# A change to a kernel

A Trainium2 kernel in raw Bass. Each change is traced through the code before it is run; then its result is given, and at the end why.

## The inputs

From the reference program:

~~~python
D_MODEL = 2048
BATCH = 1
SEQ = 512
DEPTH = 1
DEC_BATCH = 1
DEC_SEQ = 64
PAST_LEN = 512
CHUNK = 64
HEAD_DIM = 64
N_HEADS_A = D_MODEL // (2 * HEAD_DIM)
N_KV_A = max(1, N_HEADS_A // 8)
Q_PER_KV = N_HEADS_A // N_KV_A
N_HEADS_B = D_MODEL // (2 * HEAD_DIM)
WINDOW = 128
WIN_CHUNKS = WINDOW // CHUNK
ROPE_THETA = 10000.0
D_FF = 4 * D_MODEL
D_PLE = 256
Q_BLOCK = 128
LN_EPS = 1e-5
ATTN_SCALE = HEAD_DIM ** -0.5
D_A = N_HEADS_A * HEAD_DIM
D_KV_A = N_KV_A * HEAD_DIM
D_B = N_HEADS_B * HEAD_DIM
D_MIX = D_A + D_B
D_IN = D_A + 2 * D_KV_A + 3 * D_B + N_HEADS_B
SPLITS = (D_A, D_A + D_KV_A, D_A + 2 * D_KV_A, D_A + 2 * D_KV_A + D_B,
          D_A + 2 * D_KV_A + 2 * D_B, D_A + 2 * D_KV_A + 3 * D_B)
DEEPNORM_ALPHA = (2.0 * DEPTH) ** 0.25
DEEPNORM_BETA = (8.0 * DEPTH) ** -0.25
kernel_name = "hybrid_swa_sink_fox_stream_step"
_drawn_inputs = setup_inputs
def setup_inputs(seed: int = 0) -> dict:
    key = jax.random.key(seed)
    ks = jax.random.split(key, 24)
    n = jax.random.normal
    f32 = jnp.float32
    swa_len = min(WINDOW, PAST_LEN)
    return {
        "x_prompt": n(ks[0], (BATCH, SEQ, D_MODEL), f32),
        "x_sample": n(ks[1], (DEC_BATCH, DEC_SEQ, D_MODEL), f32),
        "p_prompt": n(ks[2], (DEPTH, BATCH, SEQ, D_PLE), f32),
        "p_sample": n(ks[3], (DEPTH, DEC_BATCH, DEC_SEQ, D_PLE), f32),
        "cache_swa_k": n(ks[4], (DEPTH, DEC_BATCH, swa_len, N_KV_A, HEAD_DIM), f32),
        "cache_swa_v": n(ks[5], (DEPTH, DEC_BATCH, swa_len, N_KV_A, HEAD_DIM), f32),
        "cache_fox_k": n(ks[6], (DEPTH, DEC_BATCH, PAST_LEN, N_HEADS_B, HEAD_DIM), f32),
        "cache_fox_v": n(ks[7], (DEPTH, DEC_BATCH, PAST_LEN, N_HEADS_B, HEAD_DIM), f32),
        "cache_fox_logf": jax.nn.log_sigmoid(3.0 + n(ks[8], (DEPTH, DEC_BATCH, PAST_LEN, N_HEADS_B), f32)),
        "ln0_g": 1.0 + 0.02 * n(ks[9], (D_MODEL,), f32),
        "ln0_b": 0.02 * n(ks[10], (D_MODEL,), f32),
        "w_in": n(ks[11], (DEPTH, D_MODEL, D_IN), f32) * D_MODEL ** -0.5,
        "b_f": 3.0 + 0.5 * n(ks[12], (DEPTH, N_HEADS_B), f32),
        "sinks": n(ks[13], (DEPTH, N_HEADS_A), f32),
        "w_o": n(ks[14], (DEPTH, D_MIX, D_MODEL), f32) * (D_MIX ** -0.5 * DEEPNORM_BETA),
        "ln1_g": 1.0 + 0.02 * n(ks[15], (DEPTH, D_MODEL), f32),
        "ln1_b": 0.02 * n(ks[16], (DEPTH, D_MODEL), f32),
        "w_up": n(ks[17], (DEPTH, D_MODEL, D_FF), f32) * D_MODEL ** -0.5,
        "w_down": n(ks[18], (DEPTH, D_FF, D_MODEL), f32) * (D_FF ** -0.5 * DEEPNORM_BETA),
        "ln2_g": 1.0 + 0.02 * n(ks[19], (DEPTH, D_MODEL), f32),
        "ln2_b": 0.02 * n(ks[20], (DEPTH, D_MODEL), f32),
        "w_pg": n(ks[21], (DEPTH, D_MODEL, D_MODEL), f32) * D_MODEL ** -0.5,
        "b_pg": 0.02 * n(ks[22], (DEPTH, D_MODEL), f32),
        "w_pe": n(ks[23], (DEPTH, D_PLE, D_MODEL), f32) * D_PLE ** -0.5,
    }
def setup_inputs(seed=0):
    import zlib
    import numpy as np
    out = dict(_drawn_inputs(seed))
    spreads = {}
    factors = {'cache_fox_logf': 64.0,
     'ln0_g': 2.766,
     'sinks': 44.536,
     'ln1_g': 2.931,
     'ln1_b': 3.098,
     'ln2_g': 9.548,
     'ln2_b': 9.408,
     'b_pg': 64.0,
     'cache_fox_k': 3.13,
     'cache_fox_v': 4.035,
     'ln0_b': 4.527}
    for name, (base, spread) in spreads.items():
        noise = np.random.default_rng([zlib.crc32(name.encode()), seed]).standard_normal(out[name].shape)
        drawn = base * np.exp(spread * noise) if base else spread * noise
        out[name] = __import__('jax').numpy.asarray(drawn.astype(out[name].dtype))
    for name, factor in factors.items():
        out[name] = (out[name] * factor).astype(out[name].dtype)
    return out
~~~

## The kernel

This version passes the check below. Parts that the changes do not touch are left out, as marked.

~~~python
import concourse.bass as bass
from concourse import mybir
from contextlib import ExitStack
D = 2048
PROMPT, SAMPLE = 512, 64
TOK = PROMPT + SAMPLE
HALF = TOK // 2
KT = D // 128
PAST = 512
WIN = 128
PAD = 16
PAIRS = 8
FF_BLOCKS = 16
EPS = 1e-5
ALPHA = 2.0 ** 0.25
SCALE = 0.125
NEG = -(2.0 ** 100)
RING = 4
U_KV = 0
U_QA = U_KV + 6
U_FOX = U_QA + 2 * PAIRS
U_O = U_FOX + 6 * PAIRS
U_MLP = U_O + 2 * KT
U_PE = U_MLP + 12
U_PG = U_PE + 4
UNITS = U_PG + 2 * KT
STREAMED = 16 * FF_BLOCKS - 12
T_KV = 0
T_QA = T_KV + 3
T_FOX = T_QA + PAIRS
T_O = T_FOX + 3 * PAIRS
T_MLP = T_O + KT
T_PE = T_MLP + 6
T_PG = T_PE + KT
IN_MISC = {T_KV: 1024, T_KV + 1: 0, T_MLP + 2: 0, T_MLP + 3: 1024, T_PG + 2: 0, T_PG + 3: 1024}
FF_PAIRS = 2 * FF_BLOCKS
FIRST_PAIR = 3
UPS = FF_PAIRS - FIRST_PAIR
CHUNKS = 8
DOWNS = 4 * CHUNKS
BATCHES = UPS + DOWNS
P1, P2, P6, P5, P7, P3, P4 = range(7)
ORDER = (P1, P2, P6, P5, P7, P3, P4)
EDGE_UP = (P1, P2, P3, P6, P5, P7, P4)
FIRST_DOWN = (P1, P2, P3, P4, P6, P5, P7)
PRODUCTS = 7 * BATCHES
SOURCE = {P1: 0, P2: 1, P6: 0, P5: 2, P7: 2, P3: 1, P4: 3}
SAVED = {P1: 0, P2: 1, P3: 2, P6: 3, P5: 4, P7: 5, P4: 6}
REGION = {P1: 1, P2: 3, P3: 0, P4: 2, P6: 4, P5: 5, P7: 6}
LATE = FF_PAIRS - 2
TEMP = {P6: 0, P5: 1, P7: 2, P4: 3}
LAST_UP = 7 * UPS
def ring_slot(u):
    return u % RING if u < U_PE else (u + 3) % RING
def ring_turn(u):
    return u // RING + 1 if u < U_PE else (U_PE - ring_slot(u) + RING - 1) // RING + (u - U_PE) // RING + 1
def edge(n):
    return n == UPS - 1
def order(n):
    return EDGE_UP if edge(n) else FIRST_DOWN if n == UPS else ORDER
def batch_of(g):
    return g // 7, order(g // 7)[g % 7]
def place(n, s):
    return 7 * n + order(n).index(s)
def sums_needed(n, s):
    if edge(n) or n == UPS:
        return {P5: 1, P6: 2, P3: 3, P7: 4}.get(s, 0)
    return {P5: 1, P6: 2, P7: 3, P3: 4}.get(s, 0)
STEPS = 10
SLOTS = STEPS + 4
SWA_FIRST = 15
SWA_SLOTS = {c: c - SWA_FIRST for c in range(SWA_FIRST, SWA_FIRST + SLOTS + 1)}
SPLIT_AT = (11, 13)
# ... lines 74 to 79 stand in the diff
F_SUM = F_G + TOK
F_ALL = TOK + PAST
F_HI = F_X
F_LO = F_HI + F_ALL
F_NHI = F_LO + F_ALL
F_NLO = F_SUM + F_ALL
F_C = F_NLO + F_ALL
F_ONE = F_C + PAST
N_CONSTS = 9
CACHE_COL = TOK
P_COLS = PAST + SAMPLE
SINK_A, SINK_B = 1, 258
LAST_SLOTS = {4: [0], 5: [1, 2], **{c: [c - 3] for c in range(6, 13)}, 13: [10, 11], 14: [12, 13]}
LAST_READY = 10
def lin(const, i, step):
    return const if i is None else i * step + const
class Chain:
    def __init__(self, eng, sem):
        self.eng, self.sem, self.n, self.i, self.step, self.start = eng, sem, 0, None, 0, 0
    def add(self, ins):
        ins.then_inc(self.sem, 1)
        self.n += 1
        return ins
    def wait(self, back=0):
        self.eng.wait_ge(self.sem, lin(self.n - back, self.i, self.step))
    def enter(self, i, step):
        self.i, self.step, self.start = i, step, self.n
    def leave(self, count):
        assert self.n - self.start == self.step, (self.n - self.start, self.step)
        self.n, self.i = self.start + self.step * count, None
class Ahead:
    def __init__(self, split):
        self.split, self.next, self.limit = split, 0, U_PE
    def upto(self, u, i=None, du=0):
        while self.next <= min(u, self.limit - 1):
            self.split(self.next, i, du)
            self.next += 1
    def leave(self, count, du):
        self.next += du * (count - 1)
def feature_tile(tensor, kt):
    if isinstance(kt, int):
        return tensor[:, kt, :]
    return tensor[:, bass.ds(kt, 1), :].rearrange("p o t -> p (o t)")
def halves(ap):
    return ap.rearrange("p (a b) -> p a b", a=2)
def freed(n):
    return n % 2, n // 2 + 2
LEAD = 8
ROWS_0 = ((0, 128), (128, 128), (256, 128), (384, 128), (512, 64))
ROWS_1 = ((0, 128), (128, 128), (256, 32), (288, 128), (416, 128), (544, 32))
LN_PARTS = ((0, ROWS_0, 0, 3), (0, ROWS_0, 3, 5), (1, ROWS_1, 0, 3), (1, ROWS_1, 3, 6), (2, ROWS_0, 0, 5))
def ln_tokens(p):
    L, rows, a, b = LN_PARTS[p]
    return rows[a][0], rows[b - 1][0] + rows[b - 1][1]
def half_order():
    return [(c, 0) for c in range(LEAD)] + [(c, 1) for c in range(LEAD)] + [(c, None) for c in range(LEAD, KT)]
def half_unit(u, c, h):
    if h == 0:
        return u + min(1 + c // 2, 3)
    return u + 1 + c // 2 if h is None else u + 4 if c == LEAD - 2 else u
def tokens_of(h):
    return slice(0, TOK) if h is None else slice(HALF * h, HALF * h + HALF)
def step_of(s):
    return (s % 2, s // 2)
def span(kind, j):
    head, qt = step_of(j)
    if kind == "swa":
        keys = 128 if qt == 0 else 256 if qt < 4 else WIN + SAMPLE
        return 512 * (j % 2) + (SINK_A if head == 0 else SINK_B - keys), 1 + keys
    return (512 * (j % 2), 128 * (qt + 1)) if qt < 4 else (0, PAST + SAMPLE)
def turn_width(kind, qt):
    if kind == "swa":
        return 128 if qt == 0 else 256 if qt < 4 else 128
    return 128 * (qt + 1) if qt < 4 else 5 * SAMPLE
def build(nc, t):
    f32, f32r = mybir.dt.float32, mybir.dt.float32r
    ACT, ALU = mybir.ActivationFunctionType, mybir.AluOpType
    AX = mybir.AxisListType.X
    outer = ExitStack()
    with outer:
        def sb(name, shape, dt=f32, scope=outer):
            return scope.enter_context(nc.sbuf_tensor(name, shape, dt))
        def sem(name):
            return outer.enter_context(nc.semaphore(name))
        ident_r = sb("ident_r", [128, 128], f32r)
        ident = ident_r.bitcast(f32)
        mean_w = sb("mean_w", [128, 1])
        cols = sb("cols", [128, 7 * KT])
        stat = sb("stat", [128, 3, 3])
        mv = sb("mv", [128, 6, 2])
        lnv = sb("lnv", [128, 6, 6])
        sb("pad", [128, PAD])
        ring = ExitStack()
        w_raw = sb("w_raw", [128, RING, 1024], f32, ring)
        w_hi = sb("w_hi", [128, RING, 1024], f32r, ring)
# ... lines 175 to 184 stand in the diff
        stage_r = sb("stage_r", [128, 7, HALF], f32r, spare)
        spare.close()
        ring.close()
        raw = [[sb(f"raw0_{q}", [128, 1024]) for q in range(4)], [None] * 4]
        o_hi, o_lo = [None] * 3, [None] * 3
        for part, o in (("hi", o_hi), ("lo", o_lo)):
            o[2] = sb(f"o_{part}2", [128, 1024], f32r)
            raw[1][0 if part == "hi" else 1] = sb("raw1_0" if part == "hi" else "raw1_1", [128, 1024])
            o[0] = sb(f"o_{part}0", [128, 1024], f32r)
            o[1] = sb(f"o_{part}1", [128, 1024], f32r)
        for q in (2, 3):
            raw[1][q] = sb(f"raw1_{q}", [128, 1024])
        lower = ExitStack()
        dop = sb("dop", [128, 7, 2, 8, HALF], f32r, lower)
        acc = sb("acc", [128, KT, TOK], f32, lower)
        lower.close()
        x_hi = sb("x_hi", [128, KT, TOK], f32r, lower)
        x_lo = sb("x_lo", [128, KT, TOK], f32r, lower)
        early = ExitStack()
        st = sb("st", [128, 2, TOK], f32, early)
        SH, WK = st[:, 0, :], st[:, 1, :]
        tri_r = sb("tri_r", [128, 128], f32r, early)
        tri_f = sb("tri_f", [128, 128], f32, early)
        swa = ExitStack()
        sums = sb("sums", [128, 2, TOK], f32, swa)
        S1, S2 = sums[:, 0, :], sums[:, 1, :]
        swa.close()
        sq1 = sb("sq1", [128, 2, TOK], f32r, swa)
        win_r = sb("win_r", [128, 256], f32r, swa)
        sinks = sb("sinks", [128, 2 * PAIRS], f32, swa)
# ... lines 215 to 220 stand in the diff
        ident_f = sb("ident_f", [128, 128], f32, swa)
        bst0 = sb("bst0", [128, 5, 24], f32, swa)
        bf = sb("bf", [16, 1], f32, swa)
        z_t = sb("z_t", [128, TOK], f32, swa)
        rot = sb("rot", [128, TOK], f32, swa)
        rot2 = sb("rot2", [128, TOK], f32, swa)
        k_rot = sb("k_rot", [128, TOK], f32, swa)
        va_t = sb("va_t", [128, TOK], f32, swa)
        ck_t = sb("ck_t", [128, WIN], f32, swa)
        cv_t = sb("cv_t", [128, WIN], f32, swa)
        swa.close()
        fox = ExitStack()
        fq1 = sb("fq1", [128, 2, TOK], f32r, fox)
# ... lines 234 to 239 stand in the diff
        fk1 = sb("fk1", [128, 2, TOK], f32r, fox)
        fk2 = sb("fk2", [128, 2, TOK], f32r, fox)
        fc1 = sb("fc1", [128, 2, PAST], f32r, fox)
        fc2 = sb("fc2", [128, 2, PAST], f32r, fox)
        fox.close()
        early.close()
        mlp = ExitStack()
        t_f = sb("t_f", [128, 8, 4, 2, HALF], f32, mlp)
        mlp.close()
        t_r = sb("t_r", [128, 8, 4, 2, HALF], f32r, mlp)
        c_blk = sb("c_blk", [128, 4, HALF], f32, mlp)
        f_blk = sb("f_blk", [128, 8, HALF], f32, mlp)
        c_two = sb("c_two", [128, 4, HALF], f32, mlp)
        mlp.close()
        sb("t_below", [128, 8, 4, 2, HALF], f32, mlp)
        sb("c_below", [128, 4, HALF], f32, mlp)
        f_blk_r = sb("f_blk_r", [128, 8, HALF], f32r, mlp)
        mlp.close()
        late = ExitStack()
        early_p = ExitStack()
        p_hi = sb("p_hi", [128, 2, TOK], f32r, late)
        pe_a = sb("pe_a", [128, 2, TOK], f32, late)
        p_lo = sb("p_lo", [128, 2, TOK], f32r, late)
        pe_b = sb("pe_b", [128, 2, TOK], f32, late)
        p_raw = sb("p_raw", [128, 2, TOK], f32, early_p)
        early_p.close()
        ln2_rows = sb("ln2_rows", [128, 2, TOK], f32, late)
        pe_c = sb("pe_c", [128, KT - 4, TOK], f32, late)
        bst2 = sb("bst2", [128, 5, 24], f32, late)
        late.close()
        lower.close()
        MEANS = (S1, ln1_rows[:, 0, :], ln2_rows[:, 0, :])
        ROOTS = (SH, ln1_rows[:, 1, :], ln2_rows[:, 1, :])
        def pe_out(k):
            return pe_a[:, k, :] if k < 2 else pe_b[:, k - 2, :] if k < 4 else pe_c[:, k - 4, :]
        hid_saved_at = nc.dram_tensor("hid_operands", [7, 128, 2, FF_PAIRS, HALF], f32, kind="Internal").ap()
        h_at = nc.dram_tensor("h_rows", [128, KT, TOK], f32, kind="Internal").ap()
        tiles_ps = [outer.enter_context(nc.psum_tensor(f"tile{k}", [128, 2, 512], f32)) for k in range(2)]
        misc = outer.enter_context(nc.psum_tensor("misc", [128, 2048], f32))
        scores_ps, turn_ps, out_ps = misc[:, 0:1024], misc[:, 1024:1536], misc[:, 1536:2048]
        def misc_halves(first):
            return misc[:, first:first + 1024].rearrange("p (a b) -> p a b", a=2)[:, :, 0:HALF]
        def stat_bank(i):
            k = i % 8 if i < 12 else (5, 7, 1, 3)[i % 4]
            return tiles_ps[k // 2][:, k % 2, :] if k < 4 else misc[:, 512 * (k - 4):512 * (k - 4) + 512]
        def stat_group(i):
            return (i // 3, i % 3) if i < 12 else ((i - 12) // 2, 3 + i % 2)
        def stat_before(i):
            return i - 8 if i < 12 else (5, 7, 9, 11)[i - 12] if i < 16 else i - 4
        def ln_bank(p, what):
            if p == 4:
                return misc[:, 1024 * what:1024 * what + TOK]
            a, b = ln_tokens(p)
            first = (1024, 0)[what] + 512 * (p % 2)
            return misc[:, first:first + b - a]
        def tile_ps(n):
            return misc_halves(IN_MISC[n]) if n in IN_MISC else tiles_ps[n % 2][:, :, 0:HALF]
        x_landed = [[sem(f"x_landed{k}_{h}") for k in range(4)] for h in range(2)]
        consts, cols_landed = sem("consts"), sem("cols_landed")
        settled = sem("settled")
        w_landed = [sem(f"w_landed{k}") for k in range(RING)]
        w_hi_done = sem("w_hi_done")
        w_split = sem("w_split")
        units_begun = sem("units_begun")
        tile_done = sem("tile_done")
        tile_free = [sem(f"tile_free{k}") for k in range(2)]
        masks = sem("masks")
        zeroed_p, zeroed_v = sem("zeroed_p"), sem("zeroed_v")
# ... lines 308 to 329 left out
        turned = sem("turned")
        turn_out = sem("turn_out")
        weighed = sem("weighed")
# ... lines 333 to 363 left out
        def sink_col(pair, head, i, dp):
            if i is None:
                return sinks[:, 2 * pair + head:2 * pair + head + 1].to_broadcast([128, 2])
            return sinks[:, bass.ds(i * (2 * dp) + (2 * pair + head), 1)].to_broadcast([128, 2])
        def sink_places(head):
            at = (SINK_A, SINK_B)[head]
# ... lines 370 to 459 left out
        def _(pe):
# ... lines 461 to 494 left out
            def half_quad(n, u, L, x_gen, widths=(128,) * 4, between=None):
# ... lines 496 to 498 left out
                for c, h in half_order():
# ... lines 500 to 509 left out
                    for j, width in enumerate(widths):
                        at = 512 * (c % 2) + 128 * j
                        ins = products(tile_ps(n + j)[0:width], w_hi[:, slot, at:at + width], w_lo[:, slot, at:at + width],
# ... lines 513 to 516 left out
            def quad(n, u, x_gen, widths=(128,) * 4):
# ... lines 518 to 520 left out
                for c in range(KT):
# ... lines 522 to 525 left out
                    for j, width in enumerate(widths):
                        at = 512 * (c % 2) + 128 * j
                        ins = products(tile_ps(n + j)[0:width], w_hi[:, slot, at:at + width], w_lo[:, slot, at:at + width],
# ... lines 529 to 651 left out
                        ins = nc.tensor.matmul(ln_bank(p, what)[:, first:first + n], v.to_broadcast([n, 128]), eye[0:n, 0:n],
                                               start=True, stop=True)
                    ins.then_inc(ln_spread, 1)
            def attend(kind, j, pair, i=None, dp=0):
                g0, dg = STEPS * pair, STEPS * dp
                q1, k1, k2 = (sq1, sk1, sk2) if kind == "swa" else (fq1, fk1, fk2)
                p, pt = (s_p, s_pt) if kind == "swa" else (f_p, f_pt)
                if j < STEPS:
                    head, qt = step_of(j)
                    if j == 0:
                        pe.wait_ge(out_free, lin(2 * pair + 1, i, 2 * dp))
                        if kind == "swa":
                            pe.wait_ge(sinks_set, lin(pair + 1, i, dp))
                    both = kind == "fox" and qt == 4
                    pe.wait_ge(exp_done, lin(g0 + j + (2 if both else 1), i, dg))
                    lhs = slice(128 * qt, 128 * qt + 128) if qt < 4 else slice(TOK - 128, TOK)
                    ins = None
                    def score(at, width, ka, kb, key, mask=None):
                        dst = scores_ps[:, at:at + width]
                        qb = q1 if kind == "swa" else fq2
                        nc.tensor.matmul(dst, q1[:, head, lhs], ka[:, head, key:key + width], start=True, stop=False)
                        last = nc.tensor.matmul(dst, qb[:, head, lhs], kb[:, head, key:key + width], start=False,
                                                stop=mask is None)
                        if mask is not None:
                            m, mw = mask
                            last = nc.tensor.matmul(scores_ps[:, at + width - mw:at + width], ident_r[:, :], m,
                                                    start=False, stop=True)
                        return last
                    at = 512 * (j % 2)
                    if kind == "swa":
                        at = span(kind, j)[0] + (1 if head == 0 else 0)
                        if qt == 0:
                            ins = score(at, 128, k1, k2, 0, (win_r[:, 128:256], 128))
                        elif qt < 4:
                            ins = score(at, 256, k1, k2, 128 * (qt - 1), (win_r[:, :], 256))
                        else:
                            score(at, 128, k1, k2, CACHE_COL)
                            ins = score(at + WIN, SAMPLE, k1, k2, PROMPT)
                    else:
                        if qt < 4:
                            ins = score(at, 128 * (qt + 1), k1, k2, 0, (tri_r[:, :], 128))
                        else:
                            score(0, PAST, fc1, fc2, 0)
                            ins = score(512, SAMPLE, k1, k2, PROMPT, (tri_r[:, 64:128], SAMPLE))
                    ins.then_inc(scored, 1)
                if 3 <= j <= STEPS + 2:
                    s = j - 3
                    head, qt = step_of(s)
                    pe.wait_ge(normed, lin(g0 + s + 1, i, dg))
                    pe.wait_ge(turn_out, lin(g0 + s + 1, i, dg))
                    if qt == 4 and i is not None:
                        settle(pe)
                    cols_ = key_cols(kind, qt, head)
                    for k, col in enumerate(cols_):
                        if qt < 4:
                            ins = nc.tensor.transpose(turn_ps[:, 128 * k:128 * k + 128], p[:, s % 4, col:col + 128], ident[:, :])
                        else:
                            keys = SAMPLE if k == len(cols_) - 1 else 128
# ... lines 710 to 719 stand in the diff
                        pe.wait_ge(cv_landed, lin(16 * (pair - PAIRS) + 16, i, 16 * dp))
                    width = 128 if qt < 4 else SAMPLE
                    dst = out_ps[:, 128 * qt:128 * qt + 128] if qt < 4 else scores_ps[:, 512 - SAMPLE:512]
                    vals = value_tiles(kind, qt)
                    for k, (vt, at) in enumerate(vals):
                        keys = SAMPLE if qt == 4 and k == len(vals) - 1 else 128
# ... lines 726 to 732 stand in the diff
            def key_cols(kind, qt, head):
                if kind == "swa":
                    first = 1 - head
                    return [first] if qt == 0 else [first, first + 128]
                return [128 * k for k in range(qt + 1)]
            def value_tiles(kind, qt):
                if kind == "swa":
                    return [(sv, 0)] if qt == 0 else [(sv, qt - 1), (sv, qt)] if qt < 4 else [(sv, 5), (sv, 4)]
                return [(fv, k) for k in range(qt + 1)] if qt < 4 else [(c_v, k) for k in range(4)] + [(fv, 4)]
            def turn_values(src):
                for k in range(4):
                    nc.tensor.transpose(scores_ps[:, 128 * k:128 * k + 128], src[:, 128 * k:128 * k + 128], ident[:, :])
                return nc.tensor.transpose(scores_ps[0:64, 512:640], src[:, 512:576], ident[:, :])
            ln_turn(0, 16)
            pe.wait_ge(zeroed_v, 2)
            ln_broadcast(0, ident_f)
            def second_spread(c, h):
                if (c, h) == (2, 0):
                    ln_turn(16, 20)
                if (c, h) == (6, 0):
                    ln_broadcast(1, ident_f)
            half_quad(T_KV, U_KV, 0, 0, (128, 128, 16, 128), between=second_spread)
            def swa_between(c, pair, i=None, dp=0):
                if pair:
                    swa_rest(c, pair - 1, i, dp)
                if c == SWA_FIRST:
                    pe.wait_ge(op_dve, lin(OP_KV + 2 * pair + 2, i, 2 * dp))
                if c >= SWA_FIRST:
                    attend("swa", SWA_SLOTS[c], pair, i, dp)
            def swa_rest(c, pair, i=None, dp=0):
                if SWA_SLOTS.get(KT + c, SLOTS) < SLOTS:
                    attend("swa", SWA_SLOTS[KT + c], pair, i, dp)
            def swa_keys_ready():
                pe.wait_ge(op_dve, OP_KV)
                pe.wait_ge(op_pool, OP_KV)
                pe.wait_ge(zeroed_p, ZERO_SWA)
                pe.wait_ge(sv_ready, 2)
                pe.wait_ge(masks, 3)
                pe.wait_ge(consts, 16 * N_CONSTS)
            def first_between(c):
                if c == 2:
                    pe.wait_ge(va_out, 1)
                    turn_values(va_t).then_inc(va_turned, 1)
                if c == SWA_FIRST:
                    swa_keys_ready()
                if c >= SWA_FIRST:
                    swa_between(c, 0)
            tile(T_QA + 1, U_QA + 2, between=first_between)
            for q in range(2, 8):
                tile(T_QA + q, U_QA + 2 * q, between=lambda c, q=q: swa_between(c, q - 1))
            def fox_between(c, q, i=None, dp=0, slots=FOX_SLOTS):
                pair = PAIRS + q
                if c == 2:
                    wait_freed(pe, T_FOX + 3 * q, i, 3 * dp)
                    pe.wait_ge(exp_done, lin(STEPS * pair + 2, i, STEPS * dp))
                    pe.wait_ge(out_free, lin(2 * pair + 1, i, 2 * dp))
                    turn_values(v_t).then_inc(v_turned, 1)
                if c == min(slots):
# ... lines 791 to 795 left out
                for j in slots.get(c, ()):
                    attend("fox", j, pair, i, dp)
# ... lines 798 to 861 left out
                    if groups < 20:
                        if groups == 0:
                            pe.wait_ge(down_evac, 7 * DOWNS)
                        ln_group(groups)
                        ln_group(groups + 1)
                        groups += 2
                if u == 2:
                    ln_broadcast(4, ident)
            quad(T_PG, U_PG, 3)
            for k in range(4, KT):
                tile(T_PG + k, U_PG + 2 * k)
        @block.scalar
        def _(act):
            def copy(out, in_, scale=1.0, func=ACT.Copy):
                return nc.scalar.activation(out, in_, func, scale=scale)
            def split(u, i, du):
                act.wait_ge(w_landed[ring_slot(u)], lin(16 * ring_turn(u), i, 4 * du))
                act.wait_ge(units_begun, lin(u + 1, i, du))
                if u == U_PE + 1:
                    act.wait_ge(prod_done, PRODUCTS)
                copy(w_hi[:, ring_slot(u), :], w_raw[:, ring_slot(u), :]).then_inc(w_hi_done, 1)
            ahead = Ahead(split)
            def ln_square(L, c, src):
                act.wait_ge(ln_cent, c + KT * (L - 1) + 1)
                act.wait_ge(ln_s2, c + KT * (L - 1) + 1)
                nc.scalar.activation(WK, src, ACT.Square).then_inc(ln_sq, 1)
            def ln_root(p):
                L, rows, a, b = LN_PARTS[p]
                if a == 0:
                    nc.scalar.activation(lnv[:, 5, :], lnv[:, 4, :], ACT.Sqrt)
                act.wait_ge(ln_var, p + 1)
                nc.scalar.activation(lnv[:, 2, a:b], lnv[:, 1, a:b], ACT.Sqrt).then_inc(ln_sd, 1)
            def ln_mean(p):
                act.wait_ge(ln_spread, 2 * p + 1)
                a, b = ln_tokens(p)
                copy(MEANS[LN_PARTS[p][0]][:, a:b], ln_bank(p, 0)).then_inc(ln_mu, 1)
            def ln_apply_halves(L, u, between):
                for c, h in half_order():
                    between(c, h)
                    if c % 2 == 0:
                        ahead.upto(half_unit(u, c, h))
                    half, at = h == 0, tokens_of(h)
                    act.wait_ge(half_mul if half else ln_mul, (LEAD if half else KT) * L + c + 1)
                    g, b = 2 * L * KT + c, (2 * L + 1) * KT + c
                    nc.scalar.activation(acc[:, c, at], acc[:, c, at], ACT.Identity, bias=cols[:, b:b + 1],
                                         scale=cols[:, g:g + 1]).then_inc(half_h if half else ln_h, 1)
                    act.wait_ge(half_h if half else ln_h, (LEAD if half else KT) * L + c + 1)
                    copy(x_hi[:, c, at], acc[:, c, at]).then_inc(half_hi if half else x_hi_done, 1)
            def ln_apply(L, gen, u, first=0, last=KT):
                for c in range(first, last):
                    if c % 2 == 0:
                        ahead.upto(u + 1 + c // 2)
                    act.wait_ge(ln_mul, KT * L + c + 1)
                    g, b = 2 * L * KT + c, (2 * L + 1) * KT + c
                    nc.scalar.activation(acc[:, c, :], acc[:, c, :], ACT.Identity, bias=cols[:, b:b + 1],
                                         scale=cols[:, g:g + 1]).then_inc(ln_h, 1)
                    act.wait_ge(ln_h, KT * L + c + 1)
                    copy(x_hi[:, c, :], acc[:, c, :]).then_inc(x_hi_done, 1)
# ... lines 920 to 932 stand in the diff
                    act.wait_ge(turned, lin(g0 + 2 + max(0, j - 3), i, dg))
                    at, width = span(kind, j)
# ... lines 935 to 940 stand in the diff
                    dst = feature_tile(acc, kt)
                    if j == 12:
                        copy(dst[:, 0:PROMPT], out_ps[:, :]).then_inc(out_free, 1)
                    else:
                        copy(dst[:, PROMPT:TOK], scores_ps[:, 512 - SAMPLE:512]).then_inc(out_free, 1)
                        if kind == "swa" and (i is not None or pair < PAIRS - 1):
                            sinks_in(pair + 1, i, dp)
            def sinks_in(pair, i=None, dp=0):
                copy(sink_places(0), sink_col(pair, 0, i, dp))
                copy(sink_places(1), sink_col(pair, 1, i, dp)).then_inc(sinks_set, 1)
            act.sem_inc(exp_done, 2)
            act.sem_inc(turn_out, 1)
            act.sem_inc(out_free, 1)
            act.dma_start(cols[:, :], t["cols"]).then_inc(cols_landed, 16)
            FURTHER = ((cos_t[:, :], "cos"), (sin_t[:, :], "sin"), (win_f[:, :], "win"), (tri_f[:, :], "tri"), (sinks[:, :], "sinks"),
                       (bf[:, :], "bf"), (ck_t[:, :], "swa_ck"), (cv_t[:, :], "swa_cv_t"), (sv[:, 5, :], "swa_cv"))
            act.wait_ge(ident_landed, 16)
            act.wait_ge(zeroed_v, 2)
            ln_root(0)
            ahead.upto(1)
            ln_mean(0)
            def second_first(c, h):
                if (c, h) == (6, 0):
                    ln_root(1)
                if (c, h) == (0, 1):
                    ln_mean(1)
                if h is None:
                    for dst, name in FURTHER[c - LEAD::KT - LEAD]:
                        act.dma_start(dst, t[name]).then_inc(consts, 16)
            act.wait_ge(cols_landed, 16)
            ln_apply_halves(0, U_KV, second_first)
            act.wait_ge(consts, 16 * N_CONSTS)
            copy(ident_r[:, :], ident_f[:, :]).then_inc(masks, 1)
            copy(tri_r[:, :], tri_f[:, :]).then_inc(masks, 1)
            copy(win_r[:, :], win_f[:, :]).then_inc(masks, 1)
            def window(dst, src, n):
                copy(dst[0:64, 0, n[0]:n[1]], src[0:64, :], SCALE if dst is sq1 else 1.0).then_inc(op_act, 1)
                copy(dst[64:128, 1, n[0]:n[1]], src[64:128, :], SCALE if dst is sq1 else 1.0).then_inc(op_act, 1)
            window(sk1, ck_t, (CACHE_COL, CACHE_COL + WIN))
            act.wait_ge(tile_done, 1)
            copy(halves(z_t[:, :]), tile_ps(T_KV)).then_inc(z_ready, 1)
            act.wait_ge(tile_done, 2)
            copy(halves(va_t[:, :]), tile_ps(T_KV + 1)).then_inc(va_out, 1)
            ahead.upto(U_KV + 9)
            def query_tile(att, i=None, dp=0):
                act.wait_ge(tile_done, lin(T_QA + att + 1, i, dp))
                act.wait_ge(turned_z, lin(5 * att + 5, i, 5 * dp))
                copy(halves(z_t[:, :]), tile_ps(T_QA + att)).then_inc(z_ready, 1)
            query_tile(0)
            act.wait_ge(rot_ready, 1)
            window(sk1, k_rot, (0, TOK))
            act.wait_ge(f_arg, 1)
            nc.scalar.activation(f_tmp[:, F_E:F_E + TOK], f_tmp[:, F_X:F_X + TOK], ACT.Exp, scale=-1.0).then_inc(f_exp, 1)
            act.wait_ge(va_turned, 1)
            copy(sv[:, 0:4, :], scores_ps[:, 0:512].rearrange("p (a b) -> p a b", a=4)).then_inc(sv_ready, 1)
            copy(sv[0:64, 4, :], scores_ps[0:64, 512:640]).then_inc(sv_ready, 1)
            act.wait_ge(sv_ready, 2)
            sinks_in(0)
# ... lines 999 to 1003 left out
            def gates(k):
                if k == 39:
                    act.wait_ge(f_sum, 1)
                    copy(f_tmp.bitcast(f32r)[:, F_HI:F_HI + TOK + PAST], f_tmp[:, F_SUM:F_SUM + TOK + PAST]).then_inc(f_hi, 1)
            def swa_part(c, att, i=None, dp=0):
# ... lines 1009 to 1012 left out
                if c == QUERY_HI_AT and att:
                    act.wait_ge(rot_ready, lin(att + 2, i, dp))
                    act.wait_ge(scored, lin(STEPS * att, i, STEPS * dp))
# ... lines 1016 to 1018 left out
            def swa_pair(q, att, i=None, dp=0):
                for c in range(KT):
                    if att == 3 and SWA_SLOTS.get(KT + c) == 12:
# ... lines 1022 to 1033 left out
            def own(dst, src, n, scale=1.0):
                copy(dst[0:64, 0, 0:n], src[0], scale).then_inc(op_act, 1)
                copy(dst[64:128, 1, 0:n], src[1], scale).then_inc(op_act, 1)
            def fox_queries(att, i=None, dp=0):
                act.wait_ge(tile_done, lin(T_FOX + 3 * att + 3, i, 3 * dp))
                ps = tile_ps(T_FOX + 3 * att + 2)
                copy(halves(fq1[0:64, 0, :]), ps[0:64], SCALE).then_inc(op_act, 1)
                copy(halves(fq1[64:128, 1, :]), ps[64:128], SCALE).then_inc(op_act, 1)
            def fox_values(att, i=None, dp=0):
                act.wait_ge(v_turned, lin(att + 1, i, dp))
                copy(fv[:, 0:4, :], scores_ps[:, 0:512].rearrange("p (a b) -> p a b", a=4)).then_inc(fv_ready, 1)
                copy(fv[0:64, 4, :], scores_ps[0:64, 512:640]).then_inc(fv_ready, 1)
            def operand_high(c):
# ... lines 1047 to 1051 left out
                copy(x_hi[:, c, :], acc[:, c, :]).then_inc(x_hi_done, 1)
            def fox_pair(q, att, i=None, dp=0):
                for c in range(3 * KT):
# ... lines 1055 to 1061 left out
                    if att is not None:
# ... lines 1063 to 1066 left out
                        for j in FOX_SLOTS.get(c, ()) if c != 46 else (SLOTS,):
                            attend("fox", j, PAIRS + att, i, dp)
                    if q is not None:
                        if c == 17:
# ... lines 1071 to 1073 left out
                            copy(halves(v_t[:, :]), tile_ps(T_FOX + 3 * q)).then_inc(tile_free[(T_FOX + 3 * q) % 2], 1)
                        if c == 33:
# ... lines 1076 to 1078 left out
                            copy(halves(k_t[:, :]), tile_ps(T_FOX + 3 * q + 1))\
# ... lines 1080 to 1096 left out
            for k in range(KT):
# ... lines 1098 to 1103 left out
                for j in LAST_SLOTS.get(k, ()):
                    attend("fox", j, 2 * PAIRS - 1)
            attend("fox", SLOTS, 2 * PAIRS - 1)
# ... lines 1107 to 1124 left out
            def temps_hi(k):
                act.wait_ge(temp_made, 4 * k + 4)
                copy(t_r[:, k, :, 0, :], t_f[:, k, :, 1, :]).then_inc(temp_hi, 1)
# ... lines 1128 to 1131 left out
            def operand_hi(g):
# ... lines 1133 to 1137 left out
                copy(o_hi[g % 3][:, :], raw[n % 2][SOURCE[s]][:, :]).then_inc(op_hi_done, 1)
            def take(n, s):
                k = ({P1: 1, P3: 0, P4: 2} if edge(n) else {P1: 1, P6: 0, P5: 3, P4: 2}).get(s)
# ... lines 1141 to 1145 left out
                copy(hidden_blk(n)[:, k, :], bank_of(n, s)).then_inc(evac[s], 1)
# ... lines 1147 to 1176 left out
            def operands_hi(v):
                act.wait_ge(f_made, 4 * v + 4)
                act.wait_ge(square_done, v + 1)
                if v >= LATE:
# ... lines 1181 to 1185 left out
                    for first, n, x in late_staging(v, 0):
                        ins = copy(x, f_blk[:, 1 + first:1 + first + n, :])
                    ins.then_inc(f_hi_done, 1)
                    return
                if v == 0:
                    act.wait_ge(ln_mul, 2 * KT)
                    copy(stage_r[:, :, :], f_blk[:, 1:8, :]).then_inc(f_hi_done, 1)
# ... lines 1193 to 1197 left out
                copy(staging(x_hi), f_blk[:, 1:8, :]).then_inc(f_hi_done, 1)
# ... lines 1199 to 1263 left out
            for n in range(UPS, BATCHES):
                for k in range(7):
                    down_slot(n, k)
                    if 7 * n + k == PRODUCTS - 20:
                        act.wait_ge(p_landed, 16)
                        copy(p_hi[:, :, :], p_raw[:, :, :]).then_inc(p_hi_done, 1)
# ... lines 1270 to 1272 left out
            for n in range(T_PE, T_PE + KT):
                ahead.upto(U_PE + (n - T_PE) // 4 + 2)
                act.wait_ge(tile_done, n + 1)
                copy(halves(pe_out(n - T_PE)), tile_ps(n)).then_inc(tile_free[n % 2], 1)
# ... lines 1277 to 1295 left out
        def _(dve):
# ... lines 1297 to 1395 left out
            def attend(kind, j, pair, i=None, dp=0):
                g0, dg = STEPS * pair, STEPS * dp
                p = s_p if kind == "swa" else f_p
                if j < STEPS:
                    dve.wait_ge(scored, lin(g0 + j + 1, i, dg))
                    at, width = span(kind, j)
                    V.reduce_max(stat[:, j % 3, 0:1], scores_ps[:, at:at + width], AX, negate=True).then_inc(negmax, 1)
                if 1 <= j <= STEPS:
                    s = (j - 1) % 3
                    dve.wait_ge(exp_done, lin(g0 + j + 2, i, dg))
                    at, width = span(kind, j - 1)
                    chain.add(V.reciprocal(stat[:, s, 2:3], stat[:, s, 1:2]))
                    chain.wait()
                    row = p[:, (j - 1) % 4, 0:width]
# ... lines 1410 to 1491 left out
            def gates(k):
# ... lines 1493 to 1501 left out
                quarter = {21: 0, 23: 1, 24: 2, 25: 3}.get(k)
# ... lines 1503 to 1563 left out
            with dve.Fori(0, 2) as i:
                chain.enter(i, 2 * STEPS)
# ... lines 1566 to 1577 left out
            def fox_pair(q, att, i=None, dp=0):
                n0, dn, df = T_FOX + 3 * (q or 0), 3 * dp, 6 * dp
                for c in range(3 * KT):
# ... lines 1581 to 1585 left out
                    if att is not None:
                        if c == 0:
                            fox_queries(att, i, dp)
                        for j in FOX_SLOTS.get(c, ()):
                            attend("fox", j, PAIRS + att, i, dp)
# ... lines 1591 to 1599 left out
            with dve.Fori(0, 3) as i:
                chain.enter(i, 2 * STEPS)
# ... lines 1602 to 1616 left out
            for k in range(KT):
# ... lines 1618 to 1621 left out
                for j in LAST_SLOTS.get(k, ()):
                    attend("fox", j, 2 * PAIRS - 1)
# ... lines 1624 to 1745 left out
            def take_down(n, s):
# ... lines 1747 to 1749 left out
                scaled = {P1: [(0, 0)], P6: [(0, 1)], P5: [(1, 1)], P4: [(1, 0)]}.get(s, []) if c == 0 else []
                if m == 0:
                    parts = {P5: [(0, 1), (1, 1)], P7: [(1, 0), (1, 1)]}.get(s, parts)
                    scaled = {P1: [(0, 0)], P3: [(0, 1)], P4: [(1, 0)], P5: [(1, 1)]}.get(s, [])
# ... lines 1754 to 1905 left out
        def _(pool):
# ... lines 1907 to 1919 left out
            pool.sem_inc(turned, 2)
            pool.sem_inc(weighed, 2)
# ... lines 1922 to 1959 left out
            def fox_pair(q, att, i=None, dp=0):
# ... lines 1961 to 1963 left out
                if att is not None:
                    duplicate(fq2, TOK, [(fq2[0:64, 0, :], fq1[0:64, 0, :]), (fq2[64:128, 1, :], fq1[64:128, 1, :])],
                              OP_FOX_A + 6 * att + 4, i, df)
                    pool.wait_ge(weighed, lin(2 + STEPS * (PAIRS + att), i, STEPS * dp))
                    if i is not None:
                        settle(pool)
                    pool.dma_start(c_v[:, :, :], dram(t["cv"], att, 1, dp).rearrange("o p k c -> p (o k) c")).then_inc(cv_landed, 16)
# ... lines 1971 to 1981 left out
                pool.wait_ge(scored, lin(STEPS * (PAIRS + q), i, STEPS * dp))
                if i is not None:
                    settle(pool)
                if q == 0:
                    pool.wait_ge(out_free, 1 + 2 * PAIRS)
                    pool.wait_ge(weighed, 2 + STEPS * PAIRS)
                    zeros(ZERO_SWA + 4, other_halves(fq2))
                for dst, name in ((fq2, "rows_q"), (fk2, "rows_k"), (fc2, "rows_c")):
                    for head, at in ((0, 64), (1, 0)):
                        pool.dma_start(dst[at:at + 4, head, :].bitcast(f32),
                                       dram(t[name], 2 * q + head, 1, 2 * dp).rearrange("o r c -> (o r) c"))\
# ... lines 1993 to 2094 left out
def kernel(x_prompt, x_sample, p_prompt, p_sample, cache_swa_k, cache_swa_v, cache_fox_k, cache_fox_v, cache_fox_logf,
# ... lines 2096 to 2111 left out
    fox = np.stack([units(vb).reshape(8, 2, 128, 1024), units(kb).reshape(8, 2, 128, 1024), units(qb).reshape(8, 2, 128, 1024)], 1)
# ... lines 2113 to 2119 left out
    parts = [quads(first), units(qa[:, 128:]), fox.reshape(48, 128, 1024), duo, units(wo[:, 256:]), up[0]]
# ... lines 2121 to 2150 left out
    t = {k[3:]: nc.dram_tensor(k, v.shape, f32, kind="ExternalInput").ap() for k, v in data.items()}
    t.update({k: nc.dram_tensor(f"out_{k}", v, f32, kind="ExternalOutput").ap() for k, v in outs.items()})
    t.update({k: nc.dram_tensor(k, v, f32, kind="Internal").ap() for k, v in scratch.items()})
# ... lines 2154 to 2167 left out
~~~

## The check

Each version is built for the chip and then run in the instruction-level simulator with its race detector on. The run must end, and the outputs must be finite and agree with the reference within bounds. A version can fail by a data race, a semaphore race, a deadlock, NaN or inf, wrong values, a read of memory that it has not written, or a refusal by the build. The simulator fills memory that was never written with NaN and refuses most reads of bytes that still belong to an earlier tile. The race detector takes semaphore waits and drains, with what follows from them, as order. Queue order serves between TensorE's matmuls and transposes, except in the row-tile case below; on another engine it does not order a compute instruction's write after an earlier compute instruction's read, whatever the distance. It also counts as data races, when nothing orders them, two engines on one PSUM bank and 32-partition quadrant, reads included; two matmuls from different row tiles of one tiling mode into one bank and quadrant; and two Pool instructions in which different Q7 cores both read or both write the same 16 partitions, the cores being counted from each operand's start partition. A wait on an engine's compute instruction covers its earlier compute instructions. Most reads of SBUF or PSUM bytes last written under another tensor's name are refused, padding included.

## Change 1, to the kernel above

~~~diff
--- before.py
+++ after.py
@@ -74,6 +74,7 @@
 FIRST_SPLIT_AT = (11, 15)
 FOX_SPLIT_AT = (0, 8, 16, 24, 32, 40)
 FIRST_FOX_SPLIT_AT = (11, 13, 27, 29, 35, 43)
+VALUES_AT = {7: (0, 1), 11: (2, 3), 13: (4,)}
 TURN_AT, ROTATE_AT, QUERY_HI_AT, QUERY_LO_AT = 2, 7, 10, 11
 FOX_SLOTS = {5 + 3 * j: [j] for j in range(SLOTS)}
 F_X, F_M, F_E, F_W, F_L, F_D, F_R, F_G = (TOK * k for k in range(2, 10))
@@ -175,10 +176,8 @@
         w_lo = sb("w_lo", [128, RING, 1024], f32r, ring)
         spare = ExitStack()
         s_p = sb("s_p", [128, 4, 2 * 128 + 1], f32, spare)
-        s_pt = sb("s_pt", [128, 2, 256], f32, spare)
         spare.close()
-        f_pt = sb("f_pt", [128, 2, 512], f32, spare)
-        c_v = sb("c_v", [128, 4, 128], f32, spare)
+        f_pt = sb("f_pt", [128, 4, 512], f32, spare)
         spare.close()
         ln1_rows = sb("ln1_rows", [128, 2, TOK], f32, spare)
         spare.close()
@@ -215,6 +214,7 @@
         sk1 = sb("sk1", [128, 2, TOK + WIN], f32r, swa)
         sk2 = sb("sk2", [128, 2, TOK + WIN], f32r, swa)
         sv = sb("sv", [128, 6, 128], f32, swa)
+        s_pt = sb("s_pt", [128, 4, 256], f32, swa)
         cos_t = sb("cos_t", [128, TOK], f32, swa)
         sin_t = sb("sin_t", [128, TOK], f32, swa)
         win_f = sb("win_f", [128, 256], f32, swa)
@@ -234,6 +234,8 @@
         fq2 = sb("fq2", [128, 2, TOK], f32r, fox)
         fv = sb("fv", [128, 5, 128], f32, fox)
         f_p = sb("f_p", [128, 4, P_COLS], f32, fox)
+        c_v = sb("c_v", [128, 4, 128], f32, fox)
+        sb("fox_pad", [128, 288], f32, fox)
         v_t = sb("v_t", [128, TOK], f32, fox)
         k_t = sb("k_t", [128, TOK], f32, fox)
         c_t = sb("c_t", [128, PAST], f32, fox)
@@ -710,10 +712,8 @@
                             ins = nc.tensor.transpose(turn_ps[0:keys, 64 * k:64 * k + 64], p[64:128, s % 4, col:col + keys],
                                                       ident[64:128, 64:128])
                     ins.then_inc(turned, 1)
-                if j >= 5 and j % 2 == 1:
-                    s = j - 4
-                    qt = step_of(s)[1]
-                    pe.wait_ge(turn_out, lin(g0 + s + 2, i, dg))
+                for qt in VALUES_AT.get(j, ()):
+                    pe.wait_ge(turn_out, lin(g0 + 2 * qt + 3, i, dg))
                     if qt == 4:
                         pe.wait_ge(exp_done, lin(g0 + STEPS + 2, i, dg))
                     if qt == 4 and kind == "fox":
@@ -726,7 +726,7 @@
                         for head in range(2):
                             rows = slice(64 * head, 64 * head + 64)
                             ins = nc.tensor.matmul(dst[rows], vt[0:keys, at, rows],
-                                                   pt[0:keys, head, width * k:width * k + width],
+                                                   pt[0:keys, (2 * qt + head) % 4, width * k:width * k + width],
                                                    start=k == 0, stop=k == len(vals) - 1)
                             if k == len(vals) - 1:
                                 ins.then_inc(weighed, 1)
@@ -920,13 +920,6 @@
             def attend(kind, j, pair, i=None, dp=0):
                 g0, dg = STEPS * pair, STEPS * dp
                 p, pt = (s_p, s_pt) if kind == "swa" else (f_p, f_pt)
-                if 3 <= j <= STEPS + 2:
-                    s = j - 3
-                    head, qt = step_of(s)
-                    act.wait_ge(turned, lin(g0 + s + 3, i, dg))
-                    act.wait_ge(weighed, lin(g0 + s + 1, i, dg))
-                    width = turn_width(kind, qt)
-                    copy(pt[:, s % 2, 0:width], turn_ps[:, 0:width]).then_inc(turn_out, 1)
                 if j < STEPS:
                     head, qt = step_of(j)
                     act.wait_ge(negmax, lin(g0 + j + 1, i, dg))
@@ -935,6 +928,13 @@
                     s = j % 3
                     nc.scalar.activation(p[:, j % 4, 0:width], scores_ps[:, at:at + width], ACT.Exp,
                                          bias=stat[:, s, 0:1], scale=1.0, accum_out=stat[:, s, 1:2]).then_inc(exp_done, 1)
+                if 3 <= j <= STEPS + 2:
+                    s = j - 3
+                    head, qt = step_of(s)
+                    act.wait_ge(turned, lin(g0 + s + 3, i, dg))
+                    act.wait_ge(weighed, lin(g0 + (2 if s < 4 else s - 1), i, dg))
+                    width = turn_width(kind, qt)
+                    copy(pt[:, s % 4, 0:width], turn_ps[:, 0:width]).then_inc(turn_out, 1)
                 if j in (12, 14):
                     act.wait_ge(weighed, lin(g0 + 2 + (8 if j == 12 else 10), i, dg))
                     kt = lin(pair, i, dp)
~~~

### Trace

1. Hunks in order.
 - `VALUES_AT = {7: (0, 1), 11: (2, 3), 13: (4,)}` is new.
 - `spare` loses `s_pt` and `c_v`; `f_pt` becomes [128,4,512].
 - `s_pt` becomes [128,4,256] in `swa`, after `sv`.
 - `c_v` plus `fox_pad` (288 words) enter `fox`, after `f_p`.
 - PE value matmuls run at slots 7, 11, 13 instead of 5, 7, 9, 11, 13; the wait is `turn_out` g0+2qt+3.
 - The value operand is `pt[..., (2 * qt + head) % 4, ...]`.
 - In ACT `attend` the turn copy moves behind the exp, waits on `weighed` g0+(2 if s<4 else s-1), and writes `pt[:, s % 4]`.

2. Space, ring part, in words per partition. The ring tensors take 3*4096 = 12288. Then `f_pt` adds 2048, giving 14336; previously the largest was `stage_r`, 12288+2016 = 14304. After `ring.close()`, the raw0 (4), raw1 (4) and o_hi/o_lo (6) blocks take 14*1024 = 14336 from the same base. `lower` therefore still begins at 14336, and `f_pt` ends exactly there. It does not reach `x_hi`.

3. Space, upper part. `x_hi` and `x_lo` end at 14336+18432 = 32768; `st`, `tri_r`, `tri_f` end at 34176. `acc` starts at 14336+32256 = 46592 and must stay clear of the `fox` scope. New `fox` size: 1152+1152+640+2304 = 5248, `c_v` 5760, pad 6048, `v_t` 6624, `k_t` 7200, `c_t` 7712, `fk1` 8864, `fk2` 10016, `fc1` 11040, `fc2` 12064. The end is 46240, 352 words below `acc`. The `swa` scope grows by 1024 to about 10832, ending near 45008. Peak use is set by `acc` and does not move.

4. New aliases between `swa` and `fox`. In `swa`, `sv` ends at 5008, `s_pt` takes 5008..6032, `cos_t` 6032..6608, `sin_t` to 7184, `win_f` to 7440, `ident_f` to 7568, `bst0` to 7688, `bf`, then `z_t` from about 7696, `rot` 8272, `rot2` 8848, `k_rot` 9424, `va_t` 10000, `ck_t` 10576, `cv_t` to 10832. Does any early-written fox tensor now meet a swa tensor that it did not meet before?
 - `v_t` (6048..6624) meets cos and sin; before, 5248..5824 against cos 5008..5584 and sin: same pair.
 - `k_t` meets sin and win_f, as before (5824..6400).
 - `c_t` meets win_f, ident_f, bst0, bf and the head of `z_t`: the same set as before.
 - `fk1` meets z_t, rot, rot2; `fk2` meets rot2, k_rot, va_t; `fc1` meets va_t, ck_t, cv_t: unchanged sets.
 - `fc2` meets none, as before.
 The only new partners are `f_p` and `c_v` against `s_pt`; the pad keeps `v_t` 16 words above it.

5. `c_v` (5248..5760) over `s_pt`. The Pool load for att 0 waits `weighed` at 2+10*8 = 82, so all PE reads of `s_pt` are complete, and the ACT copies preceded those through `turn_out`. For att = 3 the threshold is 112, the end of pair 10, so the earlier `c_v` reads are done. The PE reads it after `cv_landed`, under the same name. That closes the moved tensor.

6. `f_p` slot 3 over the first 240 words of `s_pt`. ACT writes `f_p` in pair 8. Before that, at pair 7 slot 14, ACT waits `weighed` g0+12, which is all ten. Ordered. `f_pt` over `s_p`: the first fox copy waits `turned` g0+3, past every swa transpose, and the DVE normalisation preceded those through `normed`. The later users `stage_r`, `ln1_rows` and `raw1_2`/`raw1_3` already lay over old `f_pt` and `c_v` bytes; their exact waits are partly left out, but they belong to work after the attention output is consumed.

7. Slot reuse of `pt`. `weighed` begins at 2 and gains two per qt, head 0 then head 1. Value (qt, head), s = 2qt+head, brings it to g0+3+s.
 - s=0..3 wait g0+2: the whole previous pair is finished.
 - s=4 overwrites slot 0, read by s=0, which yields g0+3 = s-1.
 - s=5 needs g0+4; s=6 needs g0+5; s=8 overwrites s=4, which yields g0+7; s=9 needs g0+8.
 Each equals s-1, so the four-slot rotation is exact. MATMULs complete in program order, as the Trainium skill's TensorE page states, so a head-0 increment also covers its earlier k.

8. Are values read before being copied? `turn_out` begins at 1. qt needs copies through s=2qt+1, which is 2qt+2 copies, giving g0+2qt+3. The wait is right for qt 0 (3), 1 (5), 3 (9), 4 (11).

9. Can the postponed values deadlock with ACT?
 - PE slot 7: transpose s=4 waits `turn_out` g0+5, copies 0..3, from ACT slots 3..6, whose `weighed` threshold is only g0+2. It then signals `turned` and runs qt 0, 1, reaching g0+6.
 - ACT slot 7: copy s=4 needs `turned` from PE slot 7 and g0+3, both from that PE slot. s=5,6,7 need 4,5,6, available.
 - PE slot 11: transpose s=8 needs copy 7; then qt 2, 3 need g0+7 and g0+9, present. Result g0+10. ACT slot 11 s=8 needs g0+7; slot 12 s=9 needs g0+8, then the `j == 12` output copy needs g0+10. All available.
 - PE slot 12: transpose s=9 needs copy 8, ACT slot 11. PE slot 13: qt 4 needs g0+11, ACT slot 12. Result g0+12, awaited by ACT slot 14.
 `LAST_SLOTS` groups 10,11 and 12,13, but the order within each engine remains the same, so no cycle forms.

10. Exp now precedes the copy. Does it overwrite `p` too soon? Exp j writes `p[:, j % 4]`, last transposed as s=j-4; the remaining wait `turned` g0+2+max(0, j-3) counts exactly j-3 transposes. The `stat` slots are covered by `negmax`. The next score waits `exp_done` alone, and the transpose overwriting `turn_ps` waits `turn_out` itself, so neither depended on the old order.

11. PSUM. `out_ps` groups qt 0 and 1 now run back to back in one bank. Each group finishes its k loop before the next start, and the two heads use different quadrants, so clearing accumulation bits harms no open group. Finished data are retained. ACT reads `out_ps` only after g0+10, while PE slot 13 writes bank 0 of `scores_ps` after `exp_done` g0+12. The first `out_ps` write is still behind the slot 0 `out_free` wait. `turn_ps` is its own bank. No new row-tile pair shares a bank.

12. Operands. Widths reach 256 for `s_pt` and 512 for `f_pt`; dtypes and partition starts are as before. The rows 64..128 copied with a 64-key transpose come from earlier full-width turns, and matmuls read only `0:keys`.

13. Weighing. No fault is found. The riskiest new access is ACT's write of `pt[:, s % 4]` while delayed values are pending; `weighed` g0+s-1 closes it. Second is `c_v` on `s_pt` bytes, closed by the Pool wait on `weighed`. The remaining risk lies in unprinted waits around `raw1_3`. The forecast is a pass.

Verdict before the run: it passes the check (chance of passing: 88 in 100).

### Result

The version passed the check. It also gave the right result on a Trainium2 chip.

## Why change 1 passed

A near version failed with a data race:

~~~text
RaceCondition: Single-core race (core 0)
WRITE(fc2) without proper synchronization with prior op READ(s_pt) which is PE instruction #1678, but this WRITE is only synchronized with PE instructions through #1676.
Prior Instruction I-2973 :  PE Matmult wait:S[turn_out]>=69 out=[dt.float32@misc_set+1920:[[2048, 64], [1, 128]]] in=[dt.float32@s_pt_set+512:[[1024, 128], [1, 128]], dt.float32@sv_set+256:[[768, 128], [1, 64]]] start_tensor_calc=True stop_tensor_calc=False tile_size=(128, 64) tile_position=(0, 0) 
Current Instruction I-31282 :  PL Memset wait:S[zeroed_p]>=4 out=[dt.float32@fc2_set+65536:[[1024, 64], [1, 512]]] mode=Const constant=0  update:S[zeroed_p]++1
~~~

From that version to this one:

~~~diff
--- before.py
+++ after.py
@@ -215,4 +215,5 @@
         sk2 = sb("sk2", [128, 2, TOK + WIN], f32r, swa)
         sv = sb("sv", [128, 6, 128], f32, swa)
+        s_pt = sb("s_pt", [128, 4, 256], f32, swa)
         cos_t = sb("cos_t", [128, TOK], f32, swa)
         sin_t = sb("sin_t", [128, TOK], f32, swa)
@@ -228,5 +229,4 @@
         ck_t = sb("ck_t", [128, WIN], f32, swa)
         cv_t = sb("cv_t", [128, WIN], f32, swa)
-        s_pt = sb("s_pt", [128, 4, 256], f32, swa)
         swa.close()
         fox = ExitStack()
@@ -235,4 +235,6 @@
         fv = sb("fv", [128, 5, 128], f32, fox)
         f_p = sb("f_p", [128, 4, P_COLS], f32, fox)
+        c_v = sb("c_v", [128, 4, 128], f32, fox)
+        sb("fox_pad", [128, 288], f32, fox)
         v_t = sb("v_t", [128, TOK], f32, fox)
         k_t = sb("k_t", [128, TOK], f32, fox)
@@ -242,5 +244,4 @@
         fc1 = sb("fc1", [128, 2, PAST], f32r, fox)
         fc2 = sb("fc2", [128, 2, PAST], f32r, fox)
-        c_v = sb("c_v", [128, 4, 128], f32, fox)
         fox.close()
         early.close()
~~~

The riskiest part is where the four-slot `s_pt` lies under the fox tensors, because each fox write over it needs a wait on PE's value matmuls.

Recounted in words from the start of the scope, `s_pt` now lies at 5008..6032 and, among the fox tensors, meets only `f_p` (to 5248), `c_v` (5248..5760) and the unused `fox_pad`. The `c_v` load first waits `weighed` at 82, after every swa value matmul. ACT's first fox exp follows its own `weighed` wait at slot 14 of pair 7. `fc2` starts at 11040, above the end of `swa` near 10832.

The near version put `s_pt` last in `swa`, at about 9808..10832, with `fc2` at 10240. The message's read is `s_pt_set+512` with `turn_out` 69 = 60+9: pair 6, qt 3, head 0, slot 2. That is 10320..10448, inside the memset's 10240..10752 on partitions 64..127. The memset was ordered only through PE #1676, not #1678. The passing version prevents this by placement: moving `s_pt` after `sv`, and `c_v` plus the pad before `v_t`. Before the change `s_pt` lay in `spare`, away from `fc2`.

The deciding rule comes from the message: a write over aliased bytes needs order after their last read. Slot reuse also holds: `weighed` g0+s-1 is exactly the count after value s-4.

The trace in hindsight. Step 4 decided it, with step 5: it found the only new fox partners of `s_pt` and that `fc2` meets none, and the `weighed` wait at 82 closes `c_v`. The layouts in steps 2 to 4 and the counts in steps 7 to 9 recount correctly. Step 10 is false in one phrase: "The next score waits `exp_done` alone". At `j == 0` the score also waits `out_free`, and for swa `sinks_set`; its conclusion stands. Step 5 says too much with "That closes the moved tensor": `dop` and `t_f` also lie over the new places of `c_v` and `s_pt`, and the trace does not check their writes, whose waits are left out. Step 6 rested on partly left-out waits for the later users `stage_r`, `ln1_rows` and `raw1_2`/`raw1_3`, and step 13 named that doubt for `raw1_3`. The simulator pass settles both for the checker. The chip gave the right result, which by itself does not prove every order.

To carry over. When a buffer moves into a scope whose bytes a later scope reuses, recompute both layouts and list each new overlapping pair, early memsets included. For each pair, find the wait that covers the last read.
